# A change to a kernel

A Trainium2 kernel in raw Bass. Each change is traced through the code before it is run; then its result is given, and at the end why.

## The inputs

From the reference program:

~~~python
D_MODEL = 1024
BATCH = 1
SEQ = 512
DEPTH = 1
CHUNK = 64
QUERY_BLOCK = 2 * CHUNK
SB_HEADS = 8
SB_HEAD_DIM = 64
SB_WIDTH = SB_HEADS * SB_HEAD_DIM
CONV_GROUPS = 8
CONV_WIDTH = D_MODEL // 2
CONV_K = 3
N_BRANCHES = 2
IN_WIDTH = 3 * SB_WIDTH + 3 * CONV_WIDTH + N_BRANCHES * D_MODEL
PEER_HEADS = 8
PEER_QUERY_DIM = 256
PEER_HALF = PEER_QUERY_DIM // 2
N_KEYS = 128
N_EXPERTS = N_KEYS * N_KEYS
PEER_TOPK = 16
PEER_TOKEN_BLOCK = 128
RMS_EPS = 1e-6
kernel_name = 'hybrid_stickbreak_shortconv_peer'
_drawn_inputs = setup_inputs
def setup_inputs(seed: int = 0) -> dict:
    key = jax.random.key(seed)
    ks = jax.random.split(key, 16)
    f32 = jnp.float32
    nrm = lambda k, shape, s: jax.random.normal(k, shape, f32) * s
    return {
        'x': nrm(ks[0], (BATCH, SEQ, D_MODEL), 1.0),
        'norm_mix': 1.0 + nrm(ks[1], (DEPTH, D_MODEL), 0.02),
        'w_in': nrm(ks[2], (DEPTH, D_MODEL, IN_WIDTH), D_MODEL ** -0.5),
        'conv_w': nrm(ks[3], (DEPTH, CONV_K, 1, CONV_WIDTH), CONV_K ** -0.5),
        'conv_b': nrm(ks[4], (DEPTH, CONV_WIDTH), 0.01),
        'w_branch_a': nrm(ks[5], (DEPTH, SB_WIDTH, D_MODEL), SB_WIDTH ** -0.5),
        'w_branch_b': nrm(ks[6], (DEPTH, CONV_WIDTH, D_MODEL), CONV_WIDTH ** -0.5),
        'w_out': nrm(ks[7], (DEPTH, D_MODEL, D_MODEL), D_MODEL ** -0.5),
        'norm_ffn': 1.0 + nrm(ks[8], (DEPTH, D_MODEL), 0.02),
        'w_q': nrm(ks[9], (DEPTH, D_MODEL, PEER_HEADS * PEER_QUERY_DIM), D_MODEL ** -0.5),
        'sub_keys': nrm(ks[10], (DEPTH, PEER_HEADS, 2, N_KEYS, PEER_HALF), PEER_HALF ** -0.5),
        'expert_u': nrm(ks[11], (DEPTH, N_EXPERTS, D_MODEL), D_MODEL ** -0.5),
        'expert_v': nrm(ks[12], (DEPTH, N_EXPERTS, D_MODEL), PEER_HEADS ** -0.5),
        'final_norm': 1.0 + nrm(ks[13], (D_MODEL,), 0.02),
    }
def setup_inputs(seed=0):
    import zlib
    import numpy as np
    out = dict(_drawn_inputs(seed))
    spreads = {}
    factors = {'conv_b': 4.98, 'final_norm': 7.535, 'norm_ffn': 2.675}
    for name, (base, spread) in spreads.items():
        noise = np.random.default_rng([zlib.crc32(name.encode()), seed]).standard_normal(out[name].shape)
        drawn = base * np.exp(spread * noise) if base else spread * noise
        out[name] = __import__('jax').numpy.asarray(drawn.astype(out[name].dtype))
    for name, factor in factors.items():
        out[name] = (out[name] * factor).astype(out[name].dtype)
    return out
~~~

## The kernel

This version passes the check below. Parts that the changes do not touch are left out, as marked.

~~~python
from contextlib import ExitStack
import numpy as np
import concourse.bass as bass
from concourse import mybir
F = mybir.dt.float32
R = mybir.dt.float32r
U32 = mybir.dt.uint32
ALU = mybir.AluOpType
ACT = mybir.ActivationFunctionType
X = mybir.AxisListType.X
ds = bass.ds
P = 128
# ... lines 13 to 22 left out
KEYS = 128
# ... lines 24 to 43 left out
STEPS = KEYS
# ... lines 45 to 329 left out
        def pair(p, r, before=None):
# ... lines 331 to 355 left out
        def gated(r, before=None):
# ... lines 357 to 535 left out
        def pair(p, r, before=None):
# ... lines 537 to 564 left out
        def gated(r, c, before=None):
# ... lines 566 to 590 left out
        gated(R0, 0, before=PAIRS - 1)
# ... lines 592 to 773 left out
        def pair(p, before=None):
# ... lines 775 to 853 left out
    best = m.put("best", 175, [P, 2, HEADS, TOPK])
    picks = m.put("picks", 176, [P, 2, HEADS, 2, TOPK], U32)
    ranked = sem("ranked")
    EACH = 32
    best8, rest8 = slice(0, 8), slice(8, 16)
    def rank(dve, g, k):
        if g < HEADS:
            of = [(MIXED, g, 0), (SPARSE, g, 1)]
        else:
            b, h = (g - HEADS) // PAIRS, 2 * ((g - HEADS) % PAIRS)
            of = [(b, h, 0), (b, h + 1, 0)]
        v, n0 = nc.vector, EACH * g
        parts = [(i, q, score[:, b, 2 * h + q, :], picks[:, s, h, q, :]) for i, (b, h, s) in enumerate(of) for q in range(2)]
        bests = [best[:, s, h, :] for b, h, s in of]
        places = [pos[:, s, h, :] for b, h, s in of]
        if k == 0:
            for i, q, row, _ in parts:
                v.max(top[:, i, q, best8], row).then_inc(ranked, 1)
        elif k == 1:
            dve.wait_ge(ranked, n0 + 4)
            for i, q, row, place in parts:
                v.max_index(place[:, best8], top[:, i, q, best8], row).then_inc(ranked, 1)
        elif k == 2:
            for i, q, row, _ in parts:
                v.match_replace(left[:, i, q, :], top[:, i, q, best8], row, NEG).then_inc(ranked, 1)
        elif k == 3:
            dve.wait_ge(ranked, n0 + 12)
            for i, q, _, _ in parts:
                v.max(top[:, i, q, rest8], left[:, i, q, :]).then_inc(ranked, 1)
        elif k == 4:
            dve.wait_ge(ranked, n0 + 16)
            for i, q, _, place in parts:
                v.max_index(place[:, rest8], top[:, i, q, rest8], left[:, i, q, :]).then_inc(ranked, 1)
        elif k == 5:
            for x0, x1, at, width in ((0, FULL, 0, TOPK), (FULL, TOPK, FULL * TOPK, SHORT)):
                shape = [P, 2, x1 - x0, width]
                v.tensor_tensor(cand[:, :, at:at + (x1 - x0) * width].rearrange("p u (x y) -> p u x y", y=width),
                                top[:, :, 0, x0:x1].unsqueeze(3).broadcast_to(shape),
                                top[:, :, 1, 0:width].unsqueeze(2).broadcast_to(shape), ALU.add).then_inc(ranked, 1)
        elif k == 6:
            dve.wait_ge(ranked, n0 + 22)
            for i in range(2):
                v.max(bests[i][:, best8], cand[:, i, :]).then_inc(ranked, 1)
        elif k == 7:
            dve.wait_ge(ranked, n0 + 24)
            for i in range(2):
                v.match_replace(cleft[:, i, :], bests[i][:, best8], cand[:, i, :], NEG).then_inc(ranked, 1)
        elif k == 8:
            for i in range(2):
                v.max_index(places[i][:, best8], bests[i][:, best8], cand[:, i, :]).then_inc(ranked, 1)
        elif k == 9:
            dve.wait_ge(ranked, n0 + 26)
            for i in range(2):
                v.max(bests[i][:, rest8], cleft[:, i, :]).then_inc(ranked, 1)
        elif k == 10:
            dve.wait_ge(ranked, n0 + 30)
            for i in range(2):
                v.max_index(places[i][:, rest8], bests[i][:, rest8], cleft[:, i, :]).then_inc(ranked, 1)
    return rank, ranked, EACH, best, picks, pos
G4 = 4
ROUNDS = KEYS // G4 // 2
EACH_BLOCK = P // 8
BATCHES = DT // 8
TURN = (28, 68, 92)
EVERY = (2, 1, 1)
def hot_step(k):
    b = k // EACH_BLOCK
    return TURN[b] + 2 + EVERY[b] * (k % EACH_BLOCK)
def spread_step(x):
    return hot_step(x // 2) + 2 + (x % 2 if EVERY[x // (2 * EACH_BLOCK)] == 2 else 0)
HOT = {hot_step(k): k for k in range(BATCHES)}
SPREAD = {}
for _x in range(2 * BATCHES):
    SPREAD.setdefault(spread_step(_x), []).append(_x)
SEND = {spread_step(8 * q + 7) + 1: q for q in range(BATCHES // 4)}
RANK_STEPS = {0: tuple(range(0, 16)), 1: tuple(range(29, 48, 2))}
KEYED = {0: (16, 17, 18, 20), 1: (49, 51, 53, 55), SPARSE: (57, 59, 61, 63)}
KEY_STEP = {n: (b, p) for b, steps in KEYED.items() for p, n in enumerate(steps)}
KEY_ORDER = {MIXED: 0, 0: 1, 1: 2, SPARSE: 3}
INDEXED = {0: MIXED, 63: SPARSE}
# ... lines 934 to 940 stand in the diff
EXP_ORDER = (MIXED, SPARSE, *(b for blocks in EXPS.values() for b in blocks))
ROW_GELU, ROW_GATE = 81, 88
AHEAD_AT = {19: (0, 0), 20: (0, 1), 21: (0, 2), 22: (0, 3), 23: (1, 2), 24: (1, 3), 26: (1, 0), 27: (1, 1)}
IN_UP = 212
# ... lines 945 to 951 stand in the diff
    z = n - 127
    if z <= LAST_DOT:
        return IN_UP + AFTER_UP[z]
    return min(3 * SLOTS, 2 * SLOTS + (z - LAST_DOT) * SLOTS // (2 * ROUNDS - 1 - LAST_DOT))
WIDE_RING, EARLY, LATE = 203, 7, 232
def ring_plan():
    plan, users = [], {}
    for x in range(3 * SLOTS):
        k = x % EARLY if x < WIDE_RING else x % 5 if x < LATE else (0, 1, 2, 3, 4, 7, 8)[x % 7]
        before = users.setdefault(k, [])
        plan.append((k, before[-1] + 1 if before else 0, len(before) + 1))
        before.append(x)
    return plan
PLAN = ring_plan()
def experts_program(nc, sem, psum, m, a, acc, xnT, const, score, rank_of, gain, st, hd, gd, raw, u_in, u_view, ut_full, shared, out):
    rank, ranked, EACH, best, picks, pos = rank_of
    scores_out, last_tile, tiles, w_made, x_made = shared
    ident, iota, minus = const["ident"], const["iota"], const["minus"]
    xh, xl = xnT
    uh = [m.put(f"uh{i}", kb, [P, C, P], R) for i, kb in enumerate((116, 128))]
    ul = [m.put(f"ul{i}", kb, [P, C, P], R) for i, kb in enumerate((120, 132))]
    hb = [m.put(f"hb{i}", 144 + i, [P, UT]) for i in range(4)]
    grid = [m.put(f"grid{i}", kb, [P, KEYS, 32]) for i, kb in enumerate((16, 92))]
    hot = [m.put(f"hot{i}", kb, [P, 8, 2, KEYS]) for i, kb in enumerate((152, 32))]
    sel = m.put("sel", 68, [P, NB, 3, HEADS * TOPK])
    total = m.put("total", 185.5, [P, 2, HEADS])
    eq = m.put("eq", 76, [P, HEADS * TOPK // 2, TOPK])
    ij = m.put("ij", 178, [P, 2, HEADS, TOPK])
    cell4, cell16 = (m.put(n, kb, [P, HEADS, TOPK], U32) for n, kb in (("cell4", 179), ("cell16", 179.5)))
    start4, start = (m.put(n, kb, [P, HEADS, TOPK]) for n, kb in (("start4", 171), ("start", 171.5)))
    selT = m.put("selT", 180, [P, 3, DT])
    x3 = m.put("x3", 44, [P, C, P])[:]
    x2 = m.put("x2", 40, [P, C, P])[:]
    acc3, acc2 = (acc[:, b, :].rearrange("p (c f) -> p c f", c=C) for b in (SPARSE, MIXED))
    index3 = m.put("index3", 187.25, [P, SLOTS], U32)
    index2 = m.put("index2", 185, [P, SLOTS], U32)
    weight = m.put("weight", 49, [P, SLOTS])
    dots3 = m.put("dots3", 186, [P, SLOTS])
    dots2 = m.put("dots2", 184.5, [P, SLOTS])
    gate3 = m.put("gate3", 186.5, [P, SLOTS])
    ring = [m.put(f"ring{i}", kb, [P, D]) for i, kb in enumerate(
        (187.75, 191.75, 195.75, 199.75, 203.75, 160, 164, 140, 180))]
    v_raw = [m.put(f"v_raw{i}", 52 + 16 * i, [P, G4, D]) for i in range(2)]
    vh = [m.put(f"vh{i}", kb, [P, G4, D], R) for i, kb in enumerate((16, 84))]
    vl = [m.put(f"vl{i}", kb, [P, G4, D], R) for i, kb in enumerate((152, 100))]
    dh = [m.put(f"dh{i}", kb, [P, G4, UT]) for i, kb in enumerate((168, 116))]
    dg = [m.put(f"dg{i}", kb, [P, DT // 32, G4, 32]) for i, kb in enumerate((174, 122))]
    wh = [m.put(f"dwh{i}", kb, [P, G4, DT], R) for i, kb in enumerate((32, 128))]
    wl = [m.put(f"dwl{i}", kb, [P, G4, DT], R) for i, kb in enumerate((38, 134))]
    fnorm = m.put("fnorm", 44, [P, D])
    fst = m.put("fst", 49.5, [P, 5, NB])
    ss = fst[:, 0:2, :]
    var, rs, tmp = (fst[:, i, :] for i in range(2, 5))
    last_block = ring[0]
    utp = psum[:, 6 * T:8 * T], psum[:, 0:2 * T]
    zb = [psum[:, (5 - i) * T:(6 - i) * T] for i in range(2)]
    gp = psum[:, 2 * T:3 * T], psum[:, 3 * T:4 * T]
    sums = [psum[:, i * T:(i + 1) * T] for i in range(2 * DB)]
    ut_hi, ut_sub, ut_lo, u_mm, h_done, hot_ready, g_full, g_out = (
        [sem(f"{n}{i}") for i in range(2)] for n in (
            "ut_hi", "ut_sub", "ut_lo", "u_mm", "h_done", "hot_ready", "g_full", "g_out"))
    h_out = [sem(f"h_out{i}") for i in range(4)]
    S = {n: sem(n) for n in (
        "v_half eq_hot eq_key found decoded index_ready exp_in exp_out gate_norm sel_ready selT_full selT_in "
        "hot_eq g_evac xr_ready row_used row_act weighed").split()}
    v_part = [sem(f"v_part{i}") for i in range(2)]
    row_in = [sem(f"row_in{i}") for i in range(len(ring))]
    v_in, dg_in, dh_in, v_hi, v_lo, w_f, w_hi, w_lo, mm_done = (
        [sem(f"d_{n}{i}") for i in range(2)] for n in ("v_in", "g_in", "h_in", "v_hi", "v_lo", "w_f", "w_hi", "w_lo", "mm_done"))
    Z = {n: sem("d_" + n) for n in "fn_in sum_full sq root vchain scales normed half out var added".split()}
    hv = hd.rearrange("i (r s) t -> i r s t", s=4)
    uv = u_view.rearrange("i (r s) d -> i r s d", s=4)
    vv = a["expert_v"][0].rearrange("(i r j) d -> i r (j d)", r=KEYS // G4, j=G4)
    hg = hd.rearrange("i (r j) t -> i r (j t)", j=G4)
    gv = gd.rearrange("b i (r x) -> i b r x", x=G4 * 32)
    HALF = STEPS // 2
    STORES = BATCHES // 8
    def experts_sync(sp_):
        for free in (*ut_full, *u_mm, *h_done, *g_full, *v_lo, *w_lo):
            sp_.sem_inc(free, PRIMED)
# ... lines 1032 to 1053 left out
        for r in range(1, STEPS // 4):
# ... lines 1055 to 1078 left out
        for stored in h_out:
            sp_.wait_ge(stored, (STEPS // 4 + PRIMED) * 16)
# ... lines 1081 to 1102 left out
    def first_low():
# ... lines 1104 to 1107 left out
        last.then_inc(ut_sub[0], 1)
    def experts_tensor(pe):
# ... lines 1110 to 1117 left out
        def take_high(n, q=0):
# ... lines 1119 to 1123 left out
            last.then_inc(ut_sub[s], 1)
# ... lines 1125 to 1135 left out
        def step(n, q=0):
            transposes(n + 1, q)
            products(n, q, range(0, C // 2))
            if n + 1 not in BY_VECTOR:
# ... lines 1140 to 1144 left out
            for n in range(3):
                last = nc.tensor.transpose(gp[0][:, n * P:(n + 1) * P], sel[:, b, n, :], ident[:])
            last.then_inc(S["selT_full"], 1)
        def spread(k, half, q=0):
            s, x = k % 2, 2 * k + half
            if half == 0:
                pe.wait_ge(hot_ready[s], q + (k // 2 + 1))
            pe.wait_ge(S["g_evac"], q * 4 + (x - 1 + SPREADS))
            for n in range(4):
                at = 4 * half + n
                last = nc.tensor.matmul(gp[half][:, n * P:(n + 1) * P], hot[s][:, at, 0, :], hot[s][:, at, 1, :],
                                        start=True, stop=True)
            last.then_inc(g_full[s], 1)
        def spreads(b, q):
            n0, k0 = TURN[b] + 4, EACH_BLOCK * b
            for n in range(4):
                step(n0 + n, q)
                if EVERY[b] == 2:
                    spread(k0 + n // 2, n % 2, q)
                else:
                    for half in range(2):
                        spread(k0 + n, half, 2 * q)
        def steps(first, last):
            with pe.Fori(0, (last - first) // 4) as q:
                for n in range(4):
                    step(first + n, q)
        steps(0, TURN[0])
        for b in range(DB):
            n0 = TURN[b]
            step(n0)
            turn(b)
            for n in range(n0 + 1, n0 + 4):
                step(n)
            quads = EACH_BLOCK * EVERY[b] // 4
            with pe.Fori(0, quads) as q:
                spreads(b, q)
            at = n0 + 4 + 4 * quads
            if b < DB - 1 and at < TURN[b + 1]:
                steps(at, TURN[b + 1])
        for n in range(at, STEPS - 1):
            step(n)
        products(STEPS - 1)
        def down(s, r, first=False, final=False):
            pe.wait_ge(v_lo[s], r + 1 + PRIMED)
            pe.wait_ge(w_lo[s], r + 1 + PRIMED)
            for k in range(2 * DB):
                b, half = k // 2, k % 2
                if first and k >= 4:
                    pe.wait_ge(h_done[5 - k], HALF + PRIMED)
                for j in range(G4):
                    for n, (w, v) in enumerate(((wh, vh), (wh, vl), (wl, vh))):
                        last = nc.tensor.matmul(sums[k], w[s][:, j, b * P:(b + 1) * P],
                                                v[s][:, j, half * T:(half + 1) * T],
                                                start=(first and j == 0 and n == 0),
                                                stop=(final and j == G4 - 1 and n == 2))
                if final:
                    last.then_inc(Z["sum_full"], 1)
            if not final:
                last.then_inc(mm_done[s], 1)
        pe.wait_ge(S["g_evac"], 2 * BATCHES + SPREADS)
        down(0, 0, first=True)
        down(1, 0)
        with pe.Fori(1, ROUNDS - 1) as r:
            for s in range(2):
                down(s, r)
        down(0, ROUNDS - 1)
        down(1, ROUNDS - 1, final=True)
    def exps(*blocks):
        nc.scalar.preload_act_table_set("exp_and_others")
        for b in blocks:
            gates = sel[:, b, 2, :]
            nc.scalar.wait_ge(S["exp_in"], EXP_ORDER.index(b) + 1)
            nc.scalar.activation(gates, gates, ACT.Exp, scale=st[:, 3, b:b + 1]).then_inc(S["exp_out"], 1)
    def experts_scalar(act, last_list):
        def high(n):
            s, r = n % 2, n // 2
            act.wait_ge(ut_full[s], r + 1 + PRIMED)
            act.wait_ge(u_mm[s], r + PRIMED)
            if n == 0:
                act.wait_ge(w_made[0], tiles + PRIMED)
# ... lines 1225 to 1231 stand in the diff
        def gelu(n):
            s, r = n % 2, n // 2
            act.wait_ge(u_mm[s], r + 1 + PRIMED)
            act.wait_ge(h_out[n % 4], n // 4 * 16 + PRIMED * 16)
            nc.scalar.activation(hb[n % 4][:], zb[s][:, 0:UT], ACT.Gelu).then_inc(h_done[s], 1)
            act.wait_ge(h_done[s], r + 1 + PRIMED)
            act.dma_start(hv[:, n // 4:n // 4 + 1, n % 4, :], hb[n % 4][:].unsqueeze(1)).then_inc(h_out[n % 4], 16)
        def keep(b):
            act.wait_ge(S["selT_full"], b + 1)
            nc.scalar.activation(selT[:, :, b * P:(b + 1) * P], gp[0][:, 0:3 * P].rearrange("p (q t) -> p q t", q=3),
                                 ACT.Copy).then_inc(S["selT_in"], 1)
        def evac(x):
            k, half, q = x // 2, x % 2, x // 8
            n0 = x % 8 * 4
            act.wait_ge(g_full[k % 2], k // 2 * 2 + half + 1 + PRIMED)
            if x % 8 == 0:
                act.wait_ge(g_out[q % 2], (q // 2 + PRIMED) * 16)
            nc.scalar.activation(grid[q % 2][:, :, n0:n0 + 4].rearrange("p k n -> p n k"),
                                 gp[half].rearrange("p (n k) -> p n k", n=4), ACT.Copy).then_inc(S["g_evac"], 1)
        def rows_hi(s, r):
            if isinstance(r, int) and r == 0:
                act.wait_ge(v_part[s], G4 * 16)
            else:
                act.wait_ge(v_in[s], r * 16)
            nc.scalar.activation(vh[s][:], v_raw[s][:], ACT.Copy).then_inc(v_hi[s], 1)
        def rows_weights_hi(s, r):
            act.wait_ge(dg_in[s], r * 16 + 16)
            nc.scalar.activation(wh[s][:, :, UT:DT].rearrange("p j (b n) -> p j b n", n=32),
                                 dg[s][:, UT // 32:DT // 32, :, :].rearrange("p b j n -> p j b n"), ACT.Copy)
        def weights_hi(s, r):
            act.wait_ge(w_f[s], r + 1)
            nc.scalar.activation(wh[s][:, :, 0:UT], dh[s][:], ACT.Copy).then_inc(w_hi[s], 1)
        high(0)
        low(0)
        last_list()
        for n in range(STEPS):
            if n + 1 < STEPS:
                high(n + 1)
                if n in EXPS:
                    exps(*EXPS[n])
                elif n - 1 in EXPS:
                    nc.scalar.preload_act_table_set("gelu_and_others")
                if n + 1 not in BY_VECTOR:
                    low(n + 1)
            if n - 1 in EXPS:
                gelu(n - 1)
            if n not in EXPS:
                gelu(n)
            if n == ROW_GELU:
                act.wait_ge(S["row_used"], SLOTS)
                nc.scalar.activation(dots2[:], dots2[:], ACT.Gelu).then_inc(S["row_act"], 1)
            for x in SPREAD.get(n, ()):
                evac(x)
            if n in TURN:
                keep(TURN.index(n))
        for out_ in g_out:
            act.wait_ge(out_, (STORES + PRIMED) * 16)
        rows_hi(1, 0)
        rows_weights_hi(1, 0)
        weights_hi(1, 0)
        for r in range(1, ROUNDS):
            for s in range(2):
                act.wait_ge(mm_done[s], r)
                rows_hi(s, r)
                rows_weights_hi(s, r)
                weights_hi(s, r)
                if 2 * r + s == LAST_DOT + 1:
                    act.wait_ge(S["row_used"], 2 * SLOTS)
                    nc.scalar.activation(dots3[:], dots3[:], ACT.Gelu).then_inc(S["row_act"], 1)
        def square(b, half):
            nc.scalar.activation(psum[:, 6 * T + half * T:7 * T + half * T], acc[:, b, half * T:(half + 1) * T], ACT.Square,
                                 accum_out=ss[:, half, b:b + 1]).then_inc(Z["sq"], 1)
        def root(n, b):
            act.wait_ge(Z["var"], n + 1)
            nc.scalar.activation(rs[:, b:b + 1], var[:, b:b + 1], ACT.Sqrt).then_inc(Z["root"], 1)
        nc.scalar.preload_act_table_set("sqrt_and_others")
        act.wait_ge(S["row_used"], 3 * SLOTS)
        square(SPARSE, 0)
        square(SPARSE, 1)
        root(0, SPARSE)
# ... lines 1312 to 1359 left out
    def experts_vector(dve):
# ... lines 1361 to 1473 left out
        for n in range(STEPS):
# ... lines 1475 to 1487 left out
            for b in GATED_IN.get(n, ()):
# ... lines 1489 to 1497 left out
            if n + 1 in BY_VECTOR:
# ... lines 1499 to 1505 left out
            elif n == STEPS - 6:
                weights(0, 0)
            elif n == STEPS - 5:
# ... lines 1509 to 1628 left out
~~~

## The check

Each version is built for the chip and then run in the instruction-level simulator with its race detector on. The run must end, and the outputs must be finite and agree with the reference within bounds. A version can fail by a data race, a semaphore race, a deadlock, NaN or inf, wrong values, a read of memory that it has not written, or a refusal by the build. The simulator fills memory that was never written with NaN and refuses most reads of bytes that still belong to an earlier tile.

## Change 1, to the kernel above

~~~diff
--- before.py
+++ after.py
@@ -934,7 +934,9 @@
 GATED_IN = {17: (0,), 50: (1,)}
 EXPS = {22: (0,), 54: (1,)}
 GATED_OUT = {1: SPARSE, 2: MIXED, 25: 0, 64: 1}
-BY_VECTOR = range(113, STEPS)
+BY_VECTOR = (*range(65, 71), *range(89, 95), *range(113, STEPS))
+def subtracted(n):
+    return sum(i % 2 == n % 2 and i not in BY_VECTOR for i in range(n + 1))
 FIRST_ROWS_AT, FIRST_WEIGHTS_AT = 205, 211
 FIRST_LOWS = (119, 121)
 FIRST_ACTS_AT, FIRST_GATES_AT = 21, 30
@@ -945,7 +947,7 @@
 AFTER_UP = (0, 3, 7, 11, 16, 21, 26, 32, 38, 44)
 LAST_DOT = len(AFTER_UP) - 1
 def room(n):
-    return sum((9 + 2 * len(SPREAD.get(i, ()))) * (14 if i < 30 else 11 if i < 64 else 12 if i < 110 else 7) for i in range(1, n + 1))
+    return sum((9 + 2 * len(SPREAD.get(i, ()))) * (15 if i < 30 else 13 if i < 62 else 3 if i < 70 else 14 if i < 87 else 3 if i < 94 else 13 if i < 110 else 7) for i in range(1, n + 1))
 def rows_done(n):
     if n < 128:
         return IN_UP * room(min(n, 125)) // room(125)
@@ -1225,7 +1227,7 @@
             nc.scalar.activation(uh[s][:].rearrange("p c f -> p (c f)"), utp[s], ACT.Copy).then_inc(ut_hi[s], 1)
         def low(n):
             s, r = n % 2, n // 2
-            act.wait_ge(ut_sub[s], r + 1)
+            act.wait_ge(ut_sub[s], subtracted(n))
             if n == 0:
                 act.wait_ge(w_made[1], tiles - 1 + PRIMED)
             nc.scalar.activation(ul[s][:].rearrange("p c f -> p (c f)"), utp[s], ACT.Copy).then_inc(ut_lo[s], 1)
~~~

### Trace

1. The hunks.
 - `BY_VECTOR` becomes 65..70, 89..94 and 113..127. It decides who forms the low part of a transposed key block (`utp[s]`, banks 6-7 or 0-1, into `ul[s]`). `subtracted(n)` is new and counts same-parity steps outside it.
 - `room(n)` gets new weights. It sets the Vector row count per step, `rows_done`.
 - `low(n)` waits for `subtracted(n)` on `ut_sub[s]` instead of `r + 1`.

2. Does membership survive the tensor loops? `step` tests `n + 1 not in BY_VECTOR` on a Python number, once per traced body, while `Fori` repeats that body. A range inside a repeated body would go wrong. `DT` is taken as 384: `TURN` has three entries and `down` uses `h_done[5 - k]` for k = 4, 5. `EACH_BLOCK` is `P // 8`, 16.
 - `steps(0, 28)`: bodies 0..3, repeated 7 times, n+1 = 1..28, none in the set.
 - Steps 28..31 are static. `spreads` for b=0: 8 quads, steps 32..63, n+1 = 33..64, none in.
 - at = 64: `steps(64, 68)` makes one trip, n+1 = 65..68, all in.
 - Steps 68..71 are static: 69 and 70 in, 71 and 72 out. `spreads` for b=1: 4 quads, 72..87, n+1 = 73..88, none in.
 - at = 88: one trip, n+1 = 89..92, all in. Static 92..95: 93 and 94 in, 95 and 96 out.
 - `spreads` for b=2: 96..111, n+1 up to 112, none in. The static tail 112..126 gives 113..127, all in.
 Every repeated body is uniform. Closed.

3. Does `subtracted` equal the increments? `first_low` gives `ut_sub[0]` one for n=0; `take_high` adds one per step outside the set.
 - n=0: 1. n=1: 1. n=64: evens 0..64 = 33, the old `r + 1`.
 - n=71: odds to 71 = 36, minus 65, 67, 69 = 33. n=72: 37 - 3 = 34.
 - n=95: 48 - 3 - 3 (89, 91, 93) = 42. n=96: 49 - 3 - 3 (90, 92, 94) = 43. n=112: 57 - 6 = 51.
 Each is exactly the increment of that step's subtraction. The old `r + 1` at 72 would have asked for 37 against 34. Scalar calls `low(n + 1)` only `if n + 1 not in BY_VECTOR`, so the three engines use one predicate.

4. Could `ut_lo[s]` be met by the wrong engine's increment, now that ownership returns to Scalar? Scalar `low(72)` follows `high(72)`, which waits `u_mm[0] >= 36 + PRIMED`: products of 70 are finished, and these need Vector's `ul` for 70. In the other direction, `high(66)` waits for products of 64 in the same way. The body of the Vector branch is left out; its waits cannot be checked, though the original already entered it at 113. The return to Scalar is ordered by the printed `u_mm` wait.

5. Does `high` keep its counts? It runs for every n+1 whatever the owner, so `ut_hi` remains r + 1. Closed.

6. Can Vector's new work close a cycle?
 - Subtraction of n+1 at Vector step n needs `high(n + 1)`, issued first in Scalar step n, before `keep`.
 - `turn(1)` follows tensor step 68; products of 68 need Vector step 67. `GATED_OUT` for block 1 is at 64. Neither needs Vector step 69.
 - `hot_step(16)` = 70 and `hot_step(32)` = 94, after the last subtractions at Vector steps 69 and 93.
 No backward wait is visible.

7. Row schedule. New sums of `room`: to 29, 3915; to 31, 4149; to 61, 8439; to 63, 8505; to 69, 8667; to 71, 8919; to 86, 11649; to 87, 11688; to 93, 11850; to 95, 12084; to 109, 14450; to 111, 14632; to 125, 15514.
 - `rows_done(63)` = 212·8505//15514 = 116, below 128, so Vector needs no `index3` row before `INDEXED[63]`. The old value was 107.
 - 128 rows need room 9367, reached at n=74 (9465). `ROW_GELU` = 81 waits `row_used >= SLOTS`; no cycle. The old schedule reached it at 76.
 - `ROW_GATE` = 88 follows the Scalar GELU of step 81.

8. Do late slot reuses move? Rings 5 and 6 (160, 164 KB) overlap `vl[0]` (152-168 KB) and serve x < 203. `rows_done(118)` = 212·15073//15514 = 205, the old value also 205; at 119 both give 206; at 123 both give 210; at 124 both give 211; at 125 both give 212. `FIRST_LOWS`, `FIRST_ROWS_AT` 205 and `FIRST_WEIGHTS_AT` 211 meet the same progress. `PLAN` depends on x only, so ring reuse counts stay.

9. Is Vector's operand legal? The Trainium skill's PSUM page lets VectorE read PSUM and take at most one PSUM tensor; `utp` is PSUM and `uh`, `ul` are SBUF. Bank collision with Scalar's read of the same `utp` needs an order after `high`; that wait is in the left-out branch, with the same two banks already used at 113 and later.

10. Weighing. No printed line yields a fault: loop bodies are uniform, counts match, row milestones hold. The riskiest access is Scalar's `low` at 71 and 72 after the handback, closed by `act.wait_ge(ut_sub[s], subtracted(n))` with 33 and 34. The residual risk is in the omitted Vector branch, such as an assumption tied to 113. The forecast is a pass.

Verdict before the run: it passes the check (chance of passing: 84 in 100).

### Result

The version passed the check. It also gave the right result on a Trainium2 chip.

## Why change 1 passed

A near version deadlocked:

~~~text
DeadlockException: Deadlock detected!
simulate(): machine quiescent with 18 timeline(s) still parked — deadlock:
  core 0 I-11542: parked on SemWait { wait: SyncWait { sync_type: semaphore, id: 190, ant_name: Some("g_full0"), wait_mode: sem_ge_imm, wait_value: Some(19), wait_reg: None }, receive_overhead_ns: 7 }
  core 0 I-1432: parked on SemWait { wait: SyncWait { sync_type: semaphore, id: 213, ant_name: Some("row_used"), wait_mode: sem_ge_imm, wait_value: Some(123), wait_reg: None }, receive_overhead_ns: 8 }
[cut]
~~~

From that version to this one:

~~~diff
--- before.py
+++ after.py
@@ -935,5 +935,7 @@
 EXPS = {22: (0,), 54: (1,)}
 GATED_OUT = {1: SPARSE, 2: MIXED, 25: 0, 64: 1}
-BY_VECTOR = (*range(65, 71), *range(87, 93), *range(113, STEPS))
+BY_VECTOR = (*range(65, 71), *range(89, 95), *range(113, STEPS))
+def subtracted(n):
+    return sum(i % 2 == n % 2 and i not in BY_VECTOR for i in range(n + 1))
 FIRST_ROWS_AT, FIRST_WEIGHTS_AT = 205, 211
 FIRST_LOWS = (119, 121)
@@ -946,5 +948,5 @@
 LAST_DOT = len(AFTER_UP) - 1
 def room(n):
-    return sum((9 + 2 * len(SPREAD.get(i, ()))) * (15 if i < 30 else 13 if i < 62 else 3 if i < 70 else 14 if i < 85 else 3 if i < 92 else 13 if i < 110 else 7) for i in range(1, n + 1))
+    return sum((9 + 2 * len(SPREAD.get(i, ()))) * (15 if i < 30 else 13 if i < 62 else 3 if i < 70 else 14 if i < 87 else 3 if i < 94 else 13 if i < 110 else 7) for i in range(1, n + 1))
 def rows_done(n):
     if n < 128:
@@ -1226,5 +1228,5 @@
         def low(n):
             s, r = n % 2, n // 2
-            act.wait_ge(ut_sub[s], r + 1)
+            act.wait_ge(ut_sub[s], subtracted(n))
             if n == 0:
                 act.wait_ge(w_made[1], tiles - 1 + PRIMED)
~~~

Scalar's return to `low(71)` after `range(65, 71)` is the easiest place to break. Tensor increments `ut_sub[s]` only for steps outside `BY_VECTOR`. By 71 the odd steps number 36, less 65, 67 and 69: 33 increments. `act.wait_ge(ut_sub[s], subtracted(n))` asks 33; at 72 it asks 34.

The near version asked `r + 1`, 36 at `low(71)`. Products of 71 then never get their low part, so spread 16 at tensor step 72 never runs. The message fits, likely: a Vector wait before hot block 18 (`hot_step(18)` = 72) would ask 18 + `PRIMED`, 19 if `PRIMED` is 1. Near `room` gives 212·8919//15408 = 122 rows by step 71, one short of `row_used` 123. Neither parked line names `ut_sub`; the code's count decides.

The passing kernel before the change was safe because 113..127 runs to the end, so Scalar never resumed.

The near `range(87, 93)` also fell inside the repeated `spreads` bodies, traced with n+1 = 73..76, so tensor would have taken 87 and 88 too (not run; it stopped earlier). Starting at 89 keeps every body uniform.

The trace in hindsight. The forecast was right. Step 3 decided it: increments counted by parity, 33 and 34 after the first gap, 42 and 43 after the second. Step 2 closed the other real risk, repeated bodies.

Step 7 is false in "The old schedule reached it at 76". The old sum is 9056 at 74 and 9212 at 75; 128 rows need 9175, so it is 75. Its new figures recount correctly.

Steps 4 and 9 rested on the left-out Vector branch. The pass, with the race detector on and on the chip, settles the doubt whether that branch was tied to 113 for the runs made.

To carry over. When a producer starts skipping some steps and the consumer later resumes, recount each wait as the increments actually made. Where such a set is tested in a loop body traced once, check that every repeat falls on the same side of it.
